# A change to a kernel

A Trainium2 kernel in Tile. Each change is traced through the code before it is run; then its result is given, and at the end why.

## The inputs

From the reference program:

~~~python
D_MODEL = 1024
BATCH = 1
SEQ = 1024
DEPTH = 2
SC_GROUPS = 8
SC_WIDTH = 512
SC_WIDTH_CONV = 3
CF_GROUPS = 8
CF_WIDTH = 512
CF_WIDTH_CONV = 31
EV_IN = 3 * SC_WIDTH + 2 * CF_WIDTH
EV_OUT_IN = SC_WIDTH + CF_WIDTH
LRU_HEADS = 8
LRU_WIDTH = 512
LRU_BLOCK = LRU_WIDTH // LRU_HEADS
LRU_CONV = 4
LRU_C = 8.0
DIL_PATTERNS = ((128, 1), (512, 4), (2048, 16))
N_DIL_GROUPS = len(DIL_PATTERNS)
DIL_HEADS = 4
DIL_HEAD_DIM = 64
DIL_OUT = DIL_HEADS * DIL_HEAD_DIM
DIL_QKV = N_DIL_GROUPS * DIL_OUT
ATTN_BLOCK = 128
OD_IN = 2 * LRU_WIDTH + 3 * DIL_QKV
OD_OUT_IN = LRU_WIDTH + DIL_OUT
D_FF = 2816
FFN_CONV = 3
N_EVEN = (DEPTH + 1) // 2
N_ODD = DEPTH // 2
EPS = 1e-6
kernel_name = "hybrid_conv_lru_dilated_trunk"
_drawn_inputs = setup_inputs
def setup_inputs(seed: int = 0) -> dict:
    key = jax.random.key(seed)
    ks = iter(jax.random.split(key, 40))
    f32 = jnp.float32
    def nrm(shape, fan_in):
        return jax.random.normal(next(ks), shape, f32) * (fan_in ** -0.5)
    def gain(shape):
        return 1.0 + 0.05 * jax.random.normal(next(ks), shape, f32)
    def bias(shape):
        return 0.01 * jax.random.normal(next(ks), shape, f32)
    u = jax.random.uniform(next(ks), (N_ODD, LRU_WIDTH), f32, minval=0.9, maxval=0.999)
    a0 = u ** (1.0 / LRU_C)
    lam = jnp.log(a0) - jnp.log1p(-a0)
    return {
        "x": jax.random.normal(next(ks), (BATCH, SEQ, D_MODEL), f32),
        "mix_norm_g": gain((DEPTH, D_MODEL)),
        "ffn_norm_g": gain((DEPTH, D_MODEL)),
        "ev_w_in": nrm((N_EVEN, D_MODEL, EV_IN), D_MODEL),
        "ev_sc_conv_w": nrm((N_EVEN, SC_WIDTH_CONV, SC_WIDTH), SC_WIDTH_CONV),
        "ev_cf_conv_w": nrm((N_EVEN, CF_WIDTH_CONV, CF_WIDTH), CF_WIDTH_CONV),
        "ev_cf_conv_b": bias((N_EVEN, CF_WIDTH)),
        "ev_cf_ln_g": gain((N_EVEN, CF_WIDTH)),
        "ev_cf_ln_b": bias((N_EVEN, CF_WIDTH)),
        "ev_w_out": nrm((N_EVEN, EV_OUT_IN, D_MODEL), EV_OUT_IN),
        "od_w_in": nrm((N_ODD, D_MODEL, OD_IN), D_MODEL),
        "od_lru_conv_w": nrm((N_ODD, LRU_CONV, LRU_WIDTH), LRU_CONV),
        "od_lru_conv_b": bias((N_ODD, LRU_WIDTH)),
        "od_lru_wa": nrm((N_ODD, LRU_HEADS, LRU_BLOCK, LRU_BLOCK), LRU_BLOCK),
        "od_lru_ba": bias((N_ODD, LRU_WIDTH)),
        "od_lru_wx": nrm((N_ODD, LRU_HEADS, LRU_BLOCK, LRU_BLOCK), LRU_BLOCK),
        "od_lru_bx": bias((N_ODD, LRU_WIDTH)),
        "od_lru_lam": lam,
        "od_q_norm_g": gain((N_ODD, DIL_HEAD_DIM)),
        "od_k_norm_g": gain((N_ODD, DIL_HEAD_DIM)),
        "od_w_out": nrm((N_ODD, OD_OUT_IN, D_MODEL), OD_OUT_IN),
        "ffn_w_gate": nrm((DEPTH, D_MODEL, D_FF), D_MODEL),
        "ffn_w_up": nrm((DEPTH, D_MODEL, D_FF), D_MODEL),
        "ffn_conv_w": nrm((DEPTH, FFN_CONV, D_FF), FFN_CONV),
        "ffn_conv_b": bias((DEPTH, D_FF)),
        "ffn_w_down": nrm((DEPTH, D_FF, D_MODEL), D_FF),
    }
def setup_inputs(seed=0):
    import zlib
    import numpy as np
    out = dict(_drawn_inputs(seed))
    spreads = {}
    factors = {'ev_cf_conv_b': 4.472,
     'ev_cf_ln_b': 8.0,
     'od_lru_conv_b': 2.811,
     'od_lru_ba': 64.0,
     'od_lru_bx': 55.104,
     'od_q_norm_g': 8.0,
     'od_k_norm_g': 8.0,
     'ffn_conv_b': 8.0}
    for name, (base, spread) in spreads.items():
        noise = np.random.default_rng([zlib.crc32(name.encode()), seed]).standard_normal(out[name].shape)
        drawn = base * np.exp(spread * noise) if base else spread * noise
        out[name] = __import__('jax').numpy.asarray(drawn.astype(out[name].dtype))
    for name, factor in factors.items():
        out[name] = (out[name] * factor).astype(out[name].dtype)
    return out
~~~

## The kernel

This version passes the check below. Parts that the changes do not touch are left out, as marked.

~~~python
import math
from contextlib import ExitStack
import numpy as np
import concourse.bass as bass
import concourse.tile as tile
from concourse import mybir
from concourse._compat import with_exitstack
F32 = mybir.dt.float32
F32R = mybir.dt.float32r
AF = mybir.ActivationFunctionType
ALU = mybir.AluOpType
AX = mybir.AxisListType
P = 128
D = 1024
S = 1024
NT = S // P
KD = D // P
EPS = 1e-6
NEG = -1.0e30
DFF = 2816
NF = DFF // P
DIL = ((128, 1), (512, 4), (2048, 16))
NH = 4
DH = 64
_C = {}
# ... lines 26 to 33 left out
NPAR = _n
U_EVIN, U_EVOUT = 0, 20
U_F = (28, 28 + 66 + 26 + 6)
U_LRU = 28 + 66
U_QKV = U_LRU + 8
U_ODOUT = U_QKV + 18
NU = U_F[1] + 66
@with_exitstack
def trunk(ctx, tc, x, wpk, par, wgate, masks, ident, out):
    nc = tc.nc
    cpool = ctx.enter_context(tc.tile_pool(name="cpool", bufs=1))
    hpool = ctx.enter_context(tc.tile_pool(name="hpool", bufs=8))
    xpool = ctx.enter_context(tc.tile_pool(name="xpool", bufs=1))
    npool = ctx.enter_context(tc.tile_pool(name="npool", bufs=1))
    wpool = ctx.enter_context(tc.tile_pool(name="wpool", bufs=4))
    rpool = ctx.enter_context(tc.tile_pool(name="rpool", bufs=2))
    dpool = ctx.enter_context(tc.tile_pool(name="dpool", bufs=1, space=bass.MemoryType.DRAM))
    uid = [0]
    def nm(s):
        uid[0] += 1
        return f"{s}_{uid[0]}"
    def h_tile():
        return hpool.tile([P, 4, 512], F32R, tag="hT", name=nm("hT"))
    def g_tile(dt=F32):
        return E["g"].tile([P, 1024], dt, tag="g", name=nm("g"))
    def x_tile(slot, a=4, b=512):
        return xpool.tile([P, a, b], F32, tag=f"x{slot}", name=nm("x"))
    class X:
        def __init__(self, at):
            self.slots = at, at + 1
            self.t = [x_tile(i) for i in self.slots]
        def c(self, c, n=1):
            a = self.t[c // 4]
            return a[:, c % 4, :] if n == 1 else a[:, c % 4:c % 4 + n, :]
    E = {}
    def e_tile(dt=F32):
        return E["e"].tile([P, 1024], dt, tag="e", name=nm("e"))
    def mm_tile():
        return E["mm"].tile([P, 1024], F32, tag="mm", name=nm("mm"))
    def tr_tile(shape):
        return E["tr"](shape)
    def open_g(st):
        E["g"] = st.enter_context(tc.tile_pool(name=nm("gp"), bufs=8, reuse_waits="tile"))
    def open_e(st):
        E["e"] = st.enter_context(tc.tile_pool(name=nm("ep"), bufs=7, reuse_waits="tile"))
        E["t"] = lambda: e_tile()[:, 0:512]
    def t_tile():
        return E["t"]()
    def open_side(st):
        for key, bufs in (("hy", 2), ("r2", 2), ("tp", 2)):
            E[key] = st.enter_context(tc.tile_pool(name=nm(key + "p"), bufs=bufs, side="right", reuse_waits="tile"))
        E["t"] = lambda: E["tp"].tile([P, 512], F32, tag="tp", name=nm("tp"))
    def open_gate(st):
        for key, bufs in (("s", 6), ("ts", 4)):
            E[key] = st.enter_context(tc.tile_pool(name=nm(key + "p"), bufs=bufs, side="left", reuse_waits="tile"))
        open_tr(st, 2)
    def open_down(st):
        E["rd"] = st.enter_context(tc.tile_pool(name=nm("rdp"), bufs=8, side="left", reuse_waits="tile"))
        E["ud"] = st.enter_context(
            tc.tile_pool(name=nm("udp"), bufs=2, space=bass.MemoryType.PSUM, reuse_waits="tile"))
        E["tr"] = lambda shape: E["ud"].tile(shape, F32, tag="ud", name=nm("ud"))
    def hy_tile():
        return E["hy"].tile([P, 4, 512], F32R, tag="hy", name=nm("hy"))
    def hw_tile():
        return wpool.tile([P, 4, 512], F32R, tag="w", name=nm("w"))
    def u_tile():
        return E["u"].tile([P, 512], F32, tag="u", name=nm("u"))
    def open_psum(st, mm_bufs, tr_bufs):
        E["mm"] = st.enter_context(
            tc.tile_pool(name=nm("mmp"), bufs=mm_bufs, space=bass.MemoryType.PSUM, reuse_waits="tile"))
        open_tr(st, tr_bufs)
    def open_tr(st, tr_bufs):
        trp = st.enter_context(
            tc.tile_pool(name=nm("trp"), bufs=tr_bufs, space=bass.MemoryType.PSUM, reuse_waits="tile"))
        E["tr"] = lambda shape: trp.tile(shape, F32, tag="tr", name=nm("tr"))
    idt = cpool.tile([P, P], F32, name="idt")
    parm = cpool.tile([P, NPAR], F32, name="parm")
    msk = cpool.tile([P, 3, P], F32, name="msk")
    one1 = cpool.tile([P, P], F32, name="one1")
    nhalf = cpool.tile([P, 8], F32, name="nhalf")
    ecst = cpool.tile([P, 4], F32, name="ecst")
# ... lines 115 to 120 left out
    def raw_tile():
        return rpool.tile([P, 1024], F32, tag="raw", name=nm("raw"))
    def fetch(u):
        raw = raw_tile()
        nc.sync.dma_start(raw, wpk[u])
        return raw
    def w_pair():
        t = hw_tile().rearrange("p (a b) c -> p a (b c)", b=2)
        return t[:, 0, :], t[:, 1, :]
    last_lo = [None]
    def split(raw, alloc, parts=(slice(0, 1024),)):
        hi, lo = w_pair() if alloc is None else (alloc(), alloc())
        for p in parts:
            nc.scalar.copy(hi[:, p], raw[:, p])
            last_lo[0] = nc.vector.tensor_sub(lo[:, p], raw[:, p], hi[:, p].bitcast(F32))
        return hi, lo
    def load_w(u, alloc=None):
        raw = raws.pop(u) if u in raws else fetch(u)
        return split(raw, alloc, cuts) if u == U_EVIN else split(raw, alloc)
    xs = [X(2 * hf) for hf in range(2)]
# ... lines 141 to 148 left out
        hf, c = i // 4, 2 * (i % 4)
# ... lines 150 to 158 left out
    def pc(name, i=0):
        c = _C[name] + i
        return parm[:, c:c + 1]
    xscr = [dpool.tile([2, P, KD, 512], F32, name=f"xscr{i}") for i in range(3)]
    fscr = [dpool.tile([NF // 2, 7, P, 512], F32, name=f"fscr{i}") for i in range(2)]
    vscr = dpool.tile([2, S, 256], F32, name="vscr")
    ascr = dpool.tile([2, S, 8], F32, name="ascr")
    oscr = dpool.tile([2, P, 1024], F32, name="oscr")
    class Pair:
        def __init__(self):
            self.t = [[h_tile() for _ in range(2)] for _ in range(2)]
        def hi(self, k):
            return self.t[0][k // 4][:, k % 4, :]
        def lo(self, k):
            return self.t[1][k // 4][:, k % 4, :]
    def mm(o, l, r, st, sp):
        nc.tensor.matmul(o, lhsT=l, rhs=r, start=st, stop=sp)
    def colvec(sm, nt, scale):
        pv = tr_tile([P, nt])
        for T in range(nt):
            mm(pv[:, T:T + 1], sm[:, T * P:(T + 1) * P], one1[:, 0:1], True, True)
        rs = cpool.tile([P, nt], F32, tag=f"rs{nt}", bufs=4, name=nm("rs"))
        nc.vector.tensor_scalar(rs, pv, scale, EPS, ALU.mult, ALU.add)
        nc.gpsimd.tensor_tensor(rs, rs, nhalf[:, :nt], ALU.pow)
        return rs
    def diag(dg, rs, nt):
        for T in range(nt):
            nc.scalar.activation(dg[:, T * P:(T + 1) * P], idt, AF.Identity, scale=rs[:, T:T + 1])
    class Norm:
        def __init__(self, n, xs):
            self.n, self.xs, self.acc, self.rs, self.dg, self.br = n, xs, {}, {}, {}, None
        def gain(self, c):
            return pc("ng", 8 * self.n + c)
        def stat(self, hf, c):
            xk = self.xs[hf].c(c)
            if hf not in self.acc:
                self.acc[hf] = npool.tile([P, 512], F32, tag="acc", name=nm("acc"))
                nc.scalar.activation(self.acc[hf], xk, AF.Square)
            else:
                sq = t_tile()
                nc.scalar.activation(sq, xk, AF.Square)
                nc.vector.tensor_add(self.acc[hf], self.acc[hf], sq)
        def prep(self, hf):
            self.rs[hf] = rs = colvec(self.acc[hf], 4, 1.0 / D)
            self.dg[hf] = t_tile()
            diag(self.dg[hf], rs, 4)
        def spread(self, hf):
            ps = tr_tile([P, 512])
            mm(ps, one1, self.dg[hf][:, 0:512], True, True)
            if self.br is None:
                self.br = npool.tile([P, 1024], F32, tag="br", name=nm("br"))
            nc.scalar.copy(self.br[:, hf * 512:(hf + 1) * 512], ps)
        def part(self, hi, lo, src, scale=None):
            if scale is None:
                nc.scalar.copy(hi, src)
                nc.vector.tensor_sub(lo, src, hi.bitcast(F32))
            else:
                nc.scalar.activation(hi, src, AF.Identity, scale=scale)
                nc.vector.scalar_tensor_tensor(lo, src, scale, hi.bitcast(F32), ALU.mult, ALU.subtract)
    class Plain(Norm):
        def __init__(self, n, xs):
            super().__init__(n, xs)
            self.hT = [Pair(), None]
        def put(self, hf, c):
            if self.hT[hf] is None:
                self.hT[hf] = Pair()
            h = self.hT[hf]
            self.part(h.hi(c), h.lo(c), self.xs[hf].c(c), self.gain(c))
    class Fast(Norm):
        def __init__(self, n, xs):
            super().__init__(n, xs)
            self.op = {}
        def tiles(self, name):
            if name not in self.op:
                a = {"T1": hy_tile, "T2": hw_tile, "T3": hw_tile}.get(name, h_tile)
                self.op[name] = (a(), a())
            return self.op[name]
        def split(self, name, k, src, scale=None):
            hi, lo = self.tiles(name)
            self.part(hi[:, k, :], lo[:, k, :], src, scale)
        def put0(self, c):
            self.split("B11" if c < 4 else "B21", c % 4, self.xs[0].c(c), self.gain(c))
        def put1(self):
            x0, x1 = self.xs[0].c, self.xs[1].c
            for k in range(4):
                t1 = x1(k)
                self.stat(1, k)
                nc.vector.tensor_sub(t1, t1, x0(k))
                nc.scalar.activation(t1, t1, AF.Identity, scale=self.gain(k))
                self.split("T1", k, t1)
            yield
            for k in range(4):
                t2 = x1(k)
                nc.vector.scalar_tensor_tensor(t2, x1(4 + k), self.gain(4 + k), t2, ALU.mult, ALU.subtract)
                self.split("T2", k, t2)
            yield
            for k in range(4):
                self.split("B22", k, x1(4 + k), self.gain(4 + k))
                self.stat(1, 4 + k)
            yield
            for k in range(4):
                t3 = x0(k)
                nc.vector.scalar_tensor_tensor(t3, t3, self.gain(k), x1(k), ALU.mult, ALU.subtract)
                self.split("T3", k, t3)
            yield
            for k in range(4):
                t4 = x0(4 + k)
                nc.vector.scalar_tensor_tensor(t4, t4, self.gain(4 + k), x1(k), ALU.mult, ALU.subtract)
                self.split("T4", k, t4)
            yield
    def in_part(ps, w, hT, hf, hook):
        wh, wl = w
        h = hT[hf]
        o = ps[:, hf * 512:(hf + 1) * 512]
        for k in range(KD):
            hook(k)
            c = slice(k * P, (k + 1) * P)
            mm(o, wh[:, c], h.hi(k), k == 0, False)
            mm(o, wl[:, c], h.hi(k), False, False)
            mm(o, wh[:, c], h.lo(k), False, k == KD - 1)
    def in_full(ps, w, hT):
        wh, wl = w
        for k in range(KD):
            c = slice(k * P, (k + 1) * P)
            for hf in range(2):
                o = ps[:, hf * 512:(hf + 1) * 512]
                mm(o, wh[:, c], hT[hf].hi(k), k == 0, False)
                mm(o, wh[:, c], hT[hf].lo(k), False, False)
            for hf in range(2):
                o = ps[:, hf * 512:(hf + 1) * 512]
                mm(o, wl[:, c], hT[hf].hi(k), False, k == KD - 1)
    def in_first(units, norm, hooks):
        pss, ws = [], []
        for hf in range(2):
            for i, u in enumerate(units):
                if hf == 0:
                    ws.append(load_w(u))
                    pss.append(mm_tile())
                in_part(pss[i], ws[i], norm.hT, hf, lambda k: hooks.get((hf, i, k), lambda: None)())
        return pss
    def in_unit(u, hT):
        w = load_w(u)
        ps = mm_tile()
        in_full(ps, w, hT)
        return ps
    def out_pair(xs, hf, cp, parts):
        ps = mm_tile()
        n = len(parts)
        t = slice(hf * 512, (hf + 1) * 512)
        for i, ((ah, al), (wh, wl)) in enumerate(parts):
            for cc in range(2):
                c = slice((2 * cp + cc) * P, (2 * cp + cc + 1) * P)
                o = ps[:, cc * 512:(cc + 1) * 512]
                mm(o, wh[:, c], ah[:, t], i == 0, False)
                mm(o, wh[:, c], al[:, t], False, False)
                mm(o, wl[:, c], ah[:, t], False, i == n - 1)
        xv = xs[hf].c(2 * cp, 2)
        nc.vector.tensor_add(xv, xv, ps.rearrange("p (a b) -> p a b", a=2))
    def conv_rest(t, src, ws, n):
        for j in range(1, n):
            nc.vector.scalar_tensor_tensor(t[:, j:], src[:, :S - j], ws(n - 1 - j), t[:, j:], ALU.mult, ALU.add)
    def rows4():
        t = [h_tile().rearrange("p (a b) c -> p a (b c)", b=2) for _ in range(2)]
        return [t[j // 2][:, j % 2, :] for j in range(4)]
    def r_tile():
        return g_tile(F32R)
    def spill(xs, n):
        def f(hf, c):
            nc.sync.dma_start(xscr[n][hf, :, c, :], xs[hf].c(c))
        return f
    def early_gate(layer, f, alloc=None):
        raw = fetch(U_F[layer] + 2 * f)
        return (raw,) + split(raw, alloc)
    class Weights:
        def __init__(self, u, early=None):
            self.made = {}
            if early is None:
                gate = fetch(u)
            else:
                gate, hi, lo = early
                for name, c in (("A11", slice(0, 512)), ("A12", slice(512, 1024))):
                    self.made[name] = (hi[:, c], lo[:, c])
            up = E["r2"].tile([P, 1024], F32, tag="r2", name=nm("r2"))
            nc.sync.dma_start(up, wpk[u + 1])
            self.s = {"A11": gate[:, 0:512], "A12": gate[:, 512:1024],
                      "A21": up[:, 0:512], "A22": up[:, 512:1024]}
        SUMS = {"S1": ("A21", "A22", ALU.add), "S2": ("S1", "A11", ALU.subtract),
                "S4": ("A12", "S2", ALU.subtract), "S3": ("A21", "A11", ALU.subtract)}
        def get(self, name):
            if name not in self.s:
                a, b, op = self.SUMS[name]
                self.s[name] = E["ts"].tile([P, 512], F32, tag="ts", name=nm("ts"))
                nc.vector.tensor_tensor(self.s[name], self.s[a], self.s[b], op)
            if name in self.made:
                return self.made.pop(name)
            w = E["s"].tile([P, 2, 512], F32R, tag="s", name=nm("s"))
            nc.scalar.copy(w[:, 0, :], self.s[name])
            nc.vector.tensor_sub(w[:, 1, :], self.s[name], w[:, 0, :].bitcast(F32))
            return w[:, 0, :], w[:, 1, :]
    def product(bank, w, b, first):
        (wh, wl), (bh, bl) = w, b
        for k in range(4):
            c = slice(k * P, (k + 1) * P)
            for j, (l, r) in enumerate(((wh[:, c], bh), (wh[:, c], bl), (wl[:, c], bh))):
                nc.tensor.matmul(bank, lhsT=l, rhs=r[:, k, :], start=first and k + j == 0,
                                 stop=k == 3 and j == 2, skip_group_check=True)
    def gate_up(layer, f, norm, w, slots):
        w, op = w or Weights(U_F[layer] + 2 * f), norm.op
        X, Y, Z = u_tile(), u_tile(), u_tile()
        lo, hi = slice(0, 512), slice(512, 1024)
        v, late = {}, []
        def evac(fn):
            late.append(fn) if f < 2 else fn()
        def flush():
            while late:
                late.pop(0)()
        def first():
            wa = x_tile(slots[0])
            v["g"], v["s5"], v["s1"] = wa[:, 0:2, :].rearrange("p a b -> p (a b)"), wa[:, 2, :], wa[:, 3, :]
            nc.scalar.copy(v["s1"], X)
        def gate():
            wb = x_tile(slots[1])
            v["t"], v["d"] = wb[:, 0:2, :].rearrange("p a b -> p (a b)"), wb[:, 2, :]
            g, t = v["g"], v["t"]
            nc.vector.tensor_mul(g, g, norm.br)
            nc.scalar.activation(t, g, AF.Identity, bias=pc(f"fb{layer}", f), scale=pc(f"fw{layer}", 44 + f))
            conv_rest(t, g, lambda i: pc(f"fw{layer}", 22 * i + f), 3)
            nc.scalar.activation(t, t, AF.Silu)
            nc.vector.tensor_mul(t, t, norm.br)
        product(X, w.get("A11"), op["B11"], True)
        evac(first)
# ... lines 390 to 393 left out
        product(Z, w.get("S1"), op["T1"], True)
        evac(lambda: nc.scalar.copy(v["s5"], Z))
        yield
        flush()
# ... lines 398 to 413 left out
        product(X, w.get("A22"), op["T4"], False)
        fs = fscr[layer][f // 2]
        nc.vector.tensor_mul(a[:, hi], t[:, hi], s5)
        if f % 2 == 0:
# ... lines 418 to 432 left out
    def down(layer, xin, make, between):
        NK = NF // 2
        steps = [(l, k) for l in range(4) for k in range(NK)]
        kp, raw, ops = {}, {}, {}
        hk = {}
        def keep(k):
            if k not in kp:
                if k < 2:
                    hk[k] = h_tile().bitcast(F32)
                    kp[k] = hk[k][:, 0:2, :]
                else:
                    q = -(k // 2)
                    if q not in hk:
                        hk[q] = h_tile().bitcast(F32)
                    kp[k] = hk[q][:, 2 * (k % 2):2 * (k % 2) + 2, :]
            return kp[k]
        def load(i):
            l, k = steps[i]
            u = U_F[layer] + 44 + 2 * k
            fs = fscr[layer][k]
            def rd():
                return E["rd"].tile([P, 2, 512], F32, tag="rd", name=nm("rd"))
            def rr():
                return rpool.tile([P, 2, 512], F32, tag="raw", name=nm("raw"))
            def acts(j):
                b = hk[i][:, 2:4, :] if i < 2 else rr() if i < 4 else rd()
                nc.sync.dma_start(b, fs[j:j + 2].rearrange("s p c -> p s c"))
                return b
            if l == 0:
                w = keep(k)
                nc.sync.dma_start(w, wpk[u:u + 2, :, 0:512].rearrange("u p c -> p u c"))
                raw[i] = (w, acts(0))
            elif l == 1:
                w = rd()
                nc.sync.dma_start(w, wpk[u:u + 2, :, 512:1024].rearrange("u p c -> p u c"))
                raw[i] = (w, acts(2))
            elif l == 2:
                w = rd()
                nc.sync.dma_start(w[:, 0, :], wpk[u, :, 512:1024])
# ... lines 472 to 477 left out
        def operands(i):
            l, k = steps[i]
            r, kt = list(raw.pop(i)), kp[k]
            if l == 1:
# ... lines 482 to 484 left out
                nc.vector.tensor_sub(kt[:, 1, :], w[:, 1, :], kt[:, 1, :])
            elif l == 2:
                nc.vector.tensor_sub(kt[:, 0, :], kt[:, 0, :], r[0][:, 0, :])
                r[0] = kt
            al = h_tile if i == 0 else hy_tile if i % 3 == 1 else hw_tile
            hi, lo = al(), al()
            for j, src in enumerate(r):
                c = slice(2 * j, 2 * j + 2)
                nc.scalar.copy(hi[:, c, :], src)
                nc.vector.tensor_sub(lo[:, c, :], src, hi[:, c, :].bitcast(F32))
            ops[i] = (hi, lo)
        LA, LO = 4, 2
# ... lines 497 to 502 left out
        yield
        xs, done = [X(2 * hf) for hf in range(2)], None
        for hf, h in ((1, 0), (0, 0), (0, 1), (1, 1)):
            for c in (4 * h, 4 * h + 2):
                nc.sync.dma_start(xs[hf].c(c, 2), xin[hf, :, c:c + 2, :])
        M = 4
        bx = [E["tr"]([P, 512]) if m < 2 else u_tile() for m in range(M)]
        bz = [u_tile() for _ in range(M)]
        def times(bank, o, w, b, first):
            hi, lo = o
            for m in range(M):
                c = slice(m * P, (m + 1) * P)
                for j, (l, r) in enumerate(((hi, hi), (hi, lo), (lo, hi))):
                    nc.tensor.matmul(bank[m], lhsT=l[:, w, c], rhs=r[:, b, :], start=first and j == 0,
                                     stop=j == 2, skip_group_check=True)
        def to_x(hf, c, bank, op=ALU.add):
            v = xs[hf].c(c)
            nc.vector.tensor_tensor(v, v, bank, op)
        operands(1)
        for i, (l, k) in enumerate(steps):
# ... lines 523 to 527 left out
            if l == 3:
                if k == 3:
                    between(done)
                times(bz, o, 0, 1, k == 0)
            else:
# ... lines 533 to 538 left out
            if l == 0:
                for m in range(M):
                    to_x(1, m, bx[m])
                for m in range(M):
                    to_x(1, m, bz[m])
            elif l == 1:
                for m in range(M):
                    to_x(0, m, bx[m])
                for m in range(M):
                    to_x(0, 4 + m, bz[m], ALU.subtract)
            elif l == 2:
                done = make(xs)
                for m in range(M):
                    to_x(0, m, bz[m], ALU.subtract)
                    done(0, m)
                for m in range(M):
                    to_x(0, 4 + m, bx[m])
                    done(0, 4 + m)
                for m in range(M):
                    to_x(1, 4 + m, bx[m])
            else:
                for m in range(M):
                    done(1, m)
                for m in range(M):
                    to_x(1, 4 + m, bz[m], ALU.subtract)
                    done(1, 4 + m)
        yield
    def ffn(layer, norm, xin, make, between, st, early):
        st2 = ExitStack()
        E["u"] = st.enter_context(
            tc.tile_pool(name=nm("up"), bufs=6, space=bass.MemoryType.PSUM, reuse_waits="tile"))
        open_gate(st2)
        w = [Weights(U_F[layer] + 2 * f, early[f]) for f in range(2)]
        more = norm.put1()
        next(more)
        next(more)
        (l0, h0), (l1, h1) = norm.xs[0].slots, norm.xs[1].slots
        slots = (h1, h0), (l0, l1)
        gen = {f: gate_up(layer, f, norm, w[f] if f < 2 else None, slots[f % 2]) for f in range(NF)}
        order = [0, 0, 1, 1, 0, 1, 0, 0, 0, 1, 0, 1, 1]
        for f in range(2, NF):
            order += [f, f - 1] + [f] * 5
        order.append(NF - 1)
        for n, f in enumerate(order):
            if n in (5, 7, 9):
                next(more)
            elif n == 8:
                norm.prep(1)
            elif n == 10:
                norm.spread(1)
            next(gen[f])
            if n == len(order) - 6:
                d = down(layer, xin, make, between)
                next(d)
            elif n == len(order) - 3:
                next(d)
        st2.close()
        st3 = ExitStack()
        open_down(st3)
        next(d)
        st3.close()
        st.close()
    def mixer0(xs, norm, hooks):
        hT = norm.hT
        us, taps, ptaps = [], [], []
        NPT = 9
        def cf_evac(j, pa, pg):
            sg, t = e_tile(), g_tile()
            nc.vector.tensor_mul(sg, norm.br, pg)
            nc.scalar.activation(sg, sg, AF.Sigmoid)
            nc.vector.tensor_mul(sg, sg, norm.br)
            nc.vector.tensor_mul(t, sg, pa)
            u = e_tile()
            nc.scalar.activation(u, t, AF.Identity, bias=pc("cfb", j), scale=pc("cfw", 4 * 30 + j))
            us.append(u)
            def dve(s):
                return lambda: nc.vector.scalar_tensor_tensor(
                    u[:, s:], t[:, :S - s], pc("cfw", 4 * (30 - s) + j), u[:, s:], ALU.mult, ALU.add)
            box = {}
            def pool(s):
                def f():
                    w = pc("cfw", 4 * (30 - s) + j)
                    if s == 1:
                        box["a"] = g_tile()
                        nc.vector.memset(box["a"][:, 0:1], 0.0)
                        nc.scalar.activation(box["a"][:, 1:], t[:, :S - 1], AF.Identity, scale=w)
                    else:
                        tmp = e_tile()
                        nc.scalar.activation(tmp[:, s:], t[:, :S - s], AF.Identity, scale=w)
                        nc.gpsimd.dma_start(box["a"][:, s:], tmp[:, s:], accum_op=ALU.add)
                return f
# ... lines 630 to 632 left out
        def run(n, m):
            for _ in range(min(m, len(ptaps))):
                ptaps.pop(0)()
            for _ in range(min(n, len(taps))):
                taps.pop(0)()
# ... lines 638 to 651 left out
        for j in range(4):
            u = U_EVIN + 8 + 3 * j
            pcv = in_unit(u, hT)
            c = e_tile()
            nc.vector.tensor_mul(c, norm.br, pcv)
            nc.vector.tensor_mul(c, c, norm.br)
            run(6, 3)
            px = in_unit(u + 1, hT)
# ... lines 660 to 662 left out
            conv_rest(t, c, lambda i: pc("scw", 4 * i + j), 3)
            nc.vector.tensor_mul(t, t, norm.br)
            run(6, 3)
            pb = in_unit(u + 2, hT)
            nc.vector.tensor_mul(t, t, pb)
            ysc.append(split(t, r_tile))
            run(6, 3)
        run(1000, 1000)
        parts = [(ysc[k], load_w(U_EVOUT + k)) for k in range(4)]
        def out_sc(i):
            out_pair(xs, i // 4, i % 4, parts)
        def colsum(on, sm):
            ps = mm_tile()
            for hf in range(2):
                s = slice(hf * 512, (hf + 1) * 512)
                mm(ps[:, s], on, sm[:, s], True, True)
            return ps
# ... lines 680 to 705 left out
        for j in range(4):
            nc.vector.tensor_mul(us[j], us[j], pr)
            nc.scalar.activation(us[j], us[j], AF.Silu, bias=pc("lnb", j), scale=pc("lng", j))
            nc.scalar.copy(vh[j], us[j])
            nc.vector.tensor_sub(vl[j], us[j], vh[j].bitcast(F32))
            ycf.append((vh[j], vl[j]))
# ... lines 712 to 714 left out
    def lru(norm):
        hT = norm.hT
        lam = parm[:, _C["lam"]:_C["lam"] + 4]
        sp = cpool.tile([P, 4], F32, name="sp")
        ab = cpool.tile([P, 4], F32, name="ab")
        z = cpool.tile([P, 4], F32, name="zz")
        z2 = cpool.tile([P, 4], F32, name="z2")
        nc.vector.scalar_tensor_tensor(ab, lam, -1.0, lam, ALU.mult, ALU.min)
        nc.gpsimd.tensor_tensor(ab, ecst, ab, ALU.pow)
        nc.vector.tensor_scalar(z, ab, 2.0, None, ALU.add)
        nc.vector.reciprocal(z, z)
        nc.vector.tensor_mul(z, z, ab)
        nc.vector.tensor_mul(z2, z, z)
        nc.vector.tensor_scalar(sp, z2, 1.0 / 17.0, 1.0 / 15.0, ALU.mult, ALU.add)
        for n in (13, 11, 9, 7, 5, 3, 1):
            nc.vector.tensor_mul(sp, sp, z2)
            nc.vector.tensor_scalar(sp, sp, 1.0 / n, None, ALU.add)
        nc.vector.tensor_mul(sp, sp, z)
        nc.vector.tensor_scalar(ab, lam, -1.0, 0.0, ALU.mult, ALU.max)
        nc.vector.scalar_tensor_tensor(sp, sp, 2.0, ab, ALU.mult, ALU.add)
        nc.vector.tensor_scalar(sp, sp, 4.0, None, ALU.mult)
        graw = raw_tile()
        nc.sync.dma_start(graw, wgate)
        gh, gl = split(graw, lambda: e_tile(F32R))
        xca, ra = ([t[:, j, :] for t in (x_tile(i, 2, 1024), x_tile(i + 1, 2, 1024)) for j in range(2)] for i in (0, 2))
        def conv(j, px):
            xc = xca[j]
            xb = e_tile()
            nc.vector.tensor_mul(xb, norm.br, px)
            nc.scalar.activation(xc, xb, AF.Identity, bias=pc("lrb", j), scale=pc("lrw", 12 + j))
            conv_rest(xc, xb, lambda i: pc("lrw", 4 * i + j), 4)
            return xc, split(xc, lambda: e_tile(F32R))
# ... lines 747 to 764 left out
        def recip(r, ix, rc):
            for q in range(4):
                s = slice(q * 256, (q + 1) * 256)
                nc.vector.tensor_scalar(rc[:, s], r[:, s], 1.0, None, ALU.add)
                nc.vector.reciprocal(rc[:, s], rc[:, s])
        def scan(r, ix, rc):
            nc.scalar.activation(r, r, AF.Sqrt)
            nc.vector.scalar_tensor_tensor(r, r, 2.0, rc, ALU.mult, ALU.mult)
            nc.gpsimd.tensor_mul(ix, ix, r)
            nc.vector.tensor_scalar(rc, rc, 2.0, -1.0, ALU.mult, ALU.add)
            nc.vector.tensor_tensor_scan(r, rc, ix, 0.0, ALU.mult, ALU.add)
            return r
# ... lines 777 to 796 left out
    def attention(ys, norm1, st):
        hT = norm1.hT
        sp_ = st.enter_context(tc.tile_pool(name="attsb", bufs=2, reuse_waits="tile"))
        pS = st.enter_context(tc.tile_pool(name="pS", bufs=2, space=bass.MemoryType.PSUM, reuse_waits="tile"))
        pT_ = st.enter_context(tc.tile_pool(name="pT", bufs=2, space=bass.MemoryType.PSUM, reuse_waits="tile"))
        pM = st.enter_context(tc.tile_pool(name="pM", bufs=2, space=bass.MemoryType.PSUM, reuse_waits="tile"))
        def small(shape, tag, bufs=4, dt=F32):
            return sp_.tile(shape, dt, tag=tag, bufs=bufs, name=nm(tag))
        def pt_tile(shape):
            return pT_.tile(shape, F32, tag="pt", name=nm("pt"))
        def project(g, which, consume):
# ... lines 808 to 810 left out
            for tt in range(4):
                ps = pM.tile([P, 2, 256], F32, tag="pm", name=nm("pq"))
                for q in range(2):
                    T = 2 * tt + q
# ... lines 815 to 831 left out
        def undefer():
            while defer:
                defer.pop(0)()
        def rstd(T):
            return norm1.rs[T // 4][:, T % 4:T % 4 + 1]
        def scaled(tt, dv, ps):
            for q in range(2):
                nc.scalar.activation(dv[:, q, :], ps[:, q, :], AF.Identity, scale=rstd(2 * tt + q))
# ... lines 840 to 856 left out
                def turn():
                    qf = qn.rearrange("p a b -> p (a b)")
                    tp = pt_tile([P, 2, 2, P])
                    for pr in range(2):
                        for q in range(2):
                            nc.tensor.transpose(
                                tp[:, pr, q, :], qf[:, q * 256 + pr * P:q * 256 + (pr + 1) * P], idt)
                    for pr in range(2):
                        src = tp[:, pr].rearrange("p q t -> p (q t)").rearrange("p (i r) -> p r i", r=d)
                        n = 256 // d
                        dv = dst[pr].rearrange("p (r i) -> p r i", r=d)[:, :, tt * n:(tt + 1) * n]
                        nc.scalar.activation(dv, src, AF.Identity, scale=gcol)
# ... lines 869 to 872 left out
            def consume(tt, ps):
                if g == 0:
                    dv = dst[tt // 2].rearrange("p (b c) -> p b c", c=256)[:, 2 * (tt % 2):2 * (tt % 2) + 2, :]
                    scaled(tt, dv, ps)
                else:
                    vs = small([P, 2, 256], "k2", 3)
                    scaled(tt, vs, ps)
                    nc.sync.dma_start(
                        vscr[g - 1, tt * 256:(tt + 1) * 256, :].rearrange("(q p) c -> p q c", p=P), vs)
# ... lines 882 to 895 left out
        def qkv(g, box):
            box["v"] = [g_tile(), g_tile()]
            box["k"], box["q"] = ([t[:, 0, :], t[:, 1, :]] for t in (x_tile(g % 2 * 2, 2, 1024), x_tile(g % 2 * 2 + 1, 2, 1024)))
            yield from v_proj(g, box["v"])
            yield from qk_proj(g, 1, box["k"])
            yield from qk_proj(g, 0, box["q"])
        def blocks(g):
            d = DIL[g][1]
            L = S // d
            if g == 2:
                return [(m * P, 1) for m in range(8)]
            return [(r * L + b * P, 2 if b else 1) for r in range(d) for b in range(L // P)]
        def attend(g, box, bi, consume):
# ... lines 909 to 911 left out
            def scores():
                sc = t["sc"] = pS.tile([P, 2, 2, 256], F32, tag="S", name=nm("S"))
# ... lines 914 to 937 left out
            def turn():
                sm = t["sm"]
                pT = t["pT"] = small([P, 2, 4, P], "pT", 2)
                for kk in range(nk):
                    tp = pt_tile([P, 4, P])
                    for h in range(NH):
                        nc.tensor.transpose(tp[:, h, :], sm[:, h, kk * P:(kk + 1) * P], idt)
                    if kk == 0:
                        nc.scalar.copy(pT[:, kk], tp)
                    else:
                        nc.vector.tensor_copy(pT[:, kk], tp)
            def values():
                o = t["sc"][:, 0]
                pT = t["pT"]
                for pr in range(2):
                    for kk in range(nk):
                        vb = bi - (nk - 1) + kk
                        for hh in range(2):
                            c = (vb % 4) * 256 + (2 * pr + hh) * DH
                            mm(o[hh * 64:(hh + 1) * 64, pr, 0:P], vs[vb // 4][:, c:c + DH], pT[:, kk, 2 * pr + hh, :],
                               kk == 0, kk == nk - 1)
                return consume(bi, t["res"], o[:, :, 0:P], pT)
            return scores, turn, values
        qgs = cpool.tile([P, 1], F32, name="qgs")
        nc.vector.tensor_scalar(qgs, pc("qg"), DH ** -0.5, None, ALU.mult)
        def keep_att(g):
            d = DIL[g][1]
            ot = [npool.tile([P, 2, 512], F32, tag="br", name=nm("ot")), small([P, 2, 512], "ot", 1)]
# ... lines 966 to 980 left out
        def run(gen, n=1):
            for _ in range(n):
                if next(gen, 0) == 0:
                    return False
            return True
# ... lines 986 to 1010 left out
        xs = {}
        def reload(hf, after):
            xs[hf] = X(2 - 2 * hf)
            for i, t in enumerate(xs[hf].t):
                nc.vector.tensor_copy(t[:, 0:4:2, 0:1].rearrange("p a b -> p (a b)"), after[:, 2 * i:2 * i + 2])
            for c in range(0, KD, 2):
                nc.sync.dma_start(xs[hf].c(c, 2), xscr[1][hf, :, c:c + 2, :])
        yh, yl = rows4(), rows4()
        for j in range(4):
            nc.scalar.copy(yh[j], ys[j])
            nc.vector.tensor_sub(yl[j], ys[j], yh[j].bitcast(F32))
        reload(0, last)
# ... lines 1023 to 1026 left out
        R = {}
        def fetch_R(T):
            R[T] = small([P, 2, 8], "R", 3)
            nc.sync.dma_start(R[T], ascr[:, T * P:(T + 1) * P, :].rearrange("g p c -> p g c"))
        at = {}
        def combine(bi, res, o, pT):
            rg = R[bi]
            oc = small([P, 2, P], "oc", 2)
            nc.scalar.copy(oc, o)
            M = small([P, 4], "M")
            nc.vector.tensor_max(M, rg[:, 0, 0:4], rg[:, 1, 0:4])
# ... lines 1038 to 1048 left out
            wf = pT.rearrange("p a b c -> p (a b c)")[:, 0:768]
            nc.scalar.copy(wf.rearrange("p (g d) -> p g d", d=DH),
                           e.rearrange("p g h -> p (g h)").unsqueeze(2).broadcast_to([P, 12, DH]))
            if bi % 4 == 0:
                at[bi // 4] = [r_tile().rearrange("p (a b) -> p a b", a=2) for _ in range(2)]
            ah, al = at[bi // 4]
            def turn():
# ... lines 1056 to 1064 left out
                nc.vector.tensor_add(vs[0], vs[0], oc)
                nc.scalar.copy(ah[:, :, t], vs[0])
                nc.vector.tensor_sub(al[:, :, t], vs[0], ah[:, :, t].bitcast(F32))
            return turn
        def lru_part(ps, hf, c, last):
            t = slice(hf * 512, (hf + 1) * 512)
            cs = slice(c * P, (c + 1) * P)
            for i, ((ah, al), (wh, wl)) in enumerate(plru):
                mm(ps, wh[:, cs], ah[:, t], i == 0, False)
                mm(ps, wh[:, cs], al[:, t], False, False)
                mm(ps, wl[:, cs], ah[:, t], False, last and i == 3)
        def att_part(ps, hf, c, first):
            cs = slice(c * P, (c + 1) * P)
            ah, al = at[hf]
            for i, (wh, wl) in enumerate(patt):
                mm(ps, wh[:, cs], ah[:, i, :], first and i == 0, False)
                mm(ps, wh[:, cs], al[:, i, :], False, False)
                mm(ps, wl[:, cs], ah[:, i, :], False, i == 1)
        def to_x(hf, c, ps):
            nc.vector.tensor_add(xs[hf].c(c), xs[hf].c(c), ps)
        def bank(name):
            return pM.tile([P, 512], F32, tag="pm", name=nm(name))
        def out_lru(hf, c):
            ps = bank("pl")
            lru_part(ps, hf, c, True)
            to_x(hf, c, ps)
        def out_att(hf, c):
            ps = bank("pa")
            att_part(ps, hf, c, True)
            to_x(hf, c, ps)
        norm = Fast(3, xs)
        keep = spill(xs, 2)
        E["tr"] = pt_tile
        E["t"] = lambda: small([P, 512], "k2", 3)
# ... lines 1099 to 1108 left out
        for n in range(10):
# ... lines 1110 to 1112 left out
            if n == 3:
                patt = [load_w(U_ODOUT + 4 + k, r_tile) for k in range(2)]
            if n == 8:
                reload(1, nmx[7])
# ... lines 1117 to 1125 left out
            if n >= 6:
                for _, _, c in f:
                    keep(0, c)
                    norm.stat(0, c)
                    norm.put0(c)
            if n >= 1:
                tn[n - 1] = att[n - 1][2]()
            if n >= 2:
                tn[n - 2]()
        norm.prep(0)
        two = [pS.tile([P, 2, 512], F32, tag="S", name=nm("po")) for _ in range(2)]
        banks = [two[0][:, 0, :], two[0][:, 1, :], bank("po"), bank("po"), two[1][:, 0, :], two[1][:, 1, :]]
        for c in range(6):
            lru_part(banks[c], 1, c, False)
            if c == 1:
                tn[7]()
            elif c == 2:
                norm.spread(0)
                early = [early_gate(1, f) for f in range(2)]
        for c in range(KD):
            if c < 6:
# ... lines 1147 to 1151 left out
            to_x(1, c, ps)
            keep(1, c)
        return norm, early
    norm = Plain(0, xs)
    for hf in range(2):
        for c in range(KD):
            norm.put(hf, c)
    for c in range(KD):
        norm.stat(0, c)
    def second():
        norm.spread(0)
        for c in range(KD):
            norm.stat(1, c)
    parts = mixer0(xs, norm, {(0, 2, 4): lambda: norm.prep(0), (1, 0, 0): second,
                              (1, 1, 4): lambda: norm.prep(1), (1, 2, 2): lambda: norm.spread(1)})
    ste.close()
    st = ExitStack()
    open_side(st)
    norm2 = Fast(2, xs)
    keep = spill(xs, 0)
    for hf in range(2):
        for cp in range(4):
            out_pair(xs, hf, cp, parts)
            if (hf, cp) == (0, 1):
                early = [early_gate(0, f, r_tile) for f in range(2)]
            elif (hf, cp) == (1, 1):
                norm2.prep(0)
            elif (hf, cp) == (1, 2):
                norm2.spread(0)
            for c in (2 * cp, 2 * cp + 1):
                keep(hf, c)
                if hf == 0:
                    norm2.stat(0, c)
                    norm2.put0(c)
    stp.close()
    stw.close()
    box = {}
    def to_mixer1(xs):
        n, keep = Plain(1, xs), spill(xs, 1)
        box["n"] = n
        def f(hf, c):
            keep(hf, c)
            n.stat(hf, c)
            n.put(hf, c)
        return f
    def between0(done):
        box["n"].prep(0)
        box["n"].spread(0)
    ffn(0, norm2, xscr[0], to_mixer1, between0, st, early)
    norm = box["n"]
    stw, ste = ExitStack(), ExitStack()
    open_g(stw)
    open_e(ste)
    open_psum(ste, 3, 2)
    ys = lru(norm)
    ste.close()
    st = ExitStack()
    norm, early = attention(ys, norm, st)
    st.close()
    stw.close()
    def to_out(xs):
        return lambda hf, c: nc.sync.dma_start(out[hf, :, c, :], xs[hf].c(c))
    st = ExitStack()
    open_side(st)
    ffn(1, norm, xscr[2], to_out, lambda done: None, st, early)
def _stationary(w):
    k, n = w.shape
    return w.reshape(k // P, P, n // P, P).transpose(2, 1, 0, 3).reshape(n // P, P, k)
def _moving(w):
    return w.reshape(w.shape[0] // P, P, w.shape[1])
def _chan(v):
    v = v.reshape(-1, v.shape[-1] // P, P)
    return v.transpose(2, 0, 1).reshape(P, -1)
def _pack(a):
# ... lines 1226 to 1231 left out
    units += list(_moving(a["ev_w_out"][0]))
    def ffn(l):
        g, u = _stationary(a["ffn_w_gate"][l]), _stationary(a["ffn_w_up"][l])
        r = []
        for f in range(NF):
            r += [g[f], u[f]]
        return r + list(_moving(a["ffn_w_down"][l]))
    units += ffn(0)
    w = a["od_w_in"][0]
    units += list(_stationary(w[:, :1024]))
# ... lines 1242 to 1246 left out
    units += list(_moving(a["od_w_out"][0]))
    units += ffn(1)
    wpk = np.stack(units)
    par = np.concatenate(
        [_chan(a["mix_norm_g"]), _chan(a["ffn_norm_g"]), _chan(a["ev_sc_conv_w"][0]), _chan(a["ev_cf_conv_w"][0]), _chan(a["ev_cf_conv_b"]),
         _chan(a["ev_cf_ln_g"]), _chan(a["ev_cf_ln_b"]), _chan(a["od_lru_conv_w"][0]),
         _chan(a["od_lru_conv_b"]), _chan(a["od_lru_ba"]), _chan(a["od_lru_bx"]), _chan(a["od_lru_lam"]),
         np.tile(a["od_q_norm_g"][0], 2)[:, None], np.tile(a["od_k_norm_g"][0], 2)[:, None],
# ... lines 1255 to 1261 left out
    wg = wg.reshape(P, 1024)
    q = np.arange(P)[:, None]
    k = np.arange(P)[None, :]
    m = np.zeros((P, 3, P), np.float32)
    m[:, 0] = np.where(k >= q, 0.0, NEG)
# ... lines 1267 to 1271 left out
def kernel(**inputs):
# ... lines 1273 to 1277 left out
    for name, a in packed.items():
        a = np.ascontiguousarray(a)
        arrays[f"in_{name}_dram"] = a
        args.append(nc.dram_tensor(f"in_{name}_dram", a.shape, F32, kind="ExternalInput").ap())
    args.append(nc.dram_tensor("out_0_dram", (2, P, KD, 512), F32, kind="ExternalOutput").ap())
# ... lines 1283 to 1287 left out
~~~

## The check

Each version is built for the chip and then run in the instruction-level simulator with its race detector on. The run must end, and the outputs must be finite and agree with the reference within bounds. A version can fail by a data race, a semaphore race, a deadlock, NaN or inf, wrong values, a read of memory that it has not written, or a refusal by the build. The simulator fills memory that was never written with NaN and refuses most reads of bytes that still belong to an earlier tile. Tile gives a tile its slot at its first write; tiles of one tag take their slots in the order in which the code first writes them, while other ready work may be reordered; a deadlock over slots is found when the kernel is built.

## Change 1, to the kernel above

~~~diff
--- before.py
+++ after.py
@@ -192,12 +192,18 @@
         def stat(self, hf, c):
             xk = self.xs[hf].c(c)
             if hf not in self.acc:
-                self.acc[hf] = npool.tile([P, 512], F32, tag="acc", name=nm("acc"))
+                self.acc[hf] = self.sums(hf)
                 nc.scalar.activation(self.acc[hf], xk, AF.Square)
             else:
                 sq = t_tile()
                 nc.scalar.activation(sq, xk, AF.Square)
                 nc.vector.tensor_add(self.acc[hf], self.acc[hf], sq)
+        def sums(self, hf):
+            return npool.tile([P, 512], F32, tag="acc", name=nm("acc"))
+        def rows(self):
+            if self.br is None:
+                self.br = npool.tile([P, 1024], F32, tag="br", name=nm("br"))
+            return self.br
         def prep(self, hf):
             self.rs[hf] = rs = colvec(self.acc[hf], 4, 1.0 / D)
             self.dg[hf] = t_tile()
@@ -205,9 +211,7 @@
         def spread(self, hf):
             ps = tr_tile([P, 512])
             mm(ps, one1, self.dg[hf][:, 0:512], True, True)
-            if self.br is None:
-                self.br = npool.tile([P, 1024], F32, tag="br", name=nm("br"))
-            nc.scalar.copy(self.br[:, hf * 512:(hf + 1) * 512], ps)
+            nc.scalar.copy(self.rows()[:, hf * 512:(hf + 1) * 512], ps)
         def part(self, hi, lo, src, scale=None):
             if scale is None:
                 nc.scalar.copy(hi, src)
@@ -228,6 +232,8 @@
         def __init__(self, n, xs):
             super().__init__(n, xs)
             self.op = {}
+        def sums(self, hf):
+            return self.rows()[:, 512:1024] if hf else super().sums(hf)
         def tiles(self, name):
             if name not in self.op:
                 a = {"T1": hy_tile, "T2": hw_tile, "T3": hw_tile}.get(name, h_tile)
@@ -563,14 +569,15 @@
                     to_x(1, 4 + m, bz[m], ALU.subtract)
                     done(1, 4 + m)
         yield
-    def ffn(layer, norm, xin, make, between, st, early):
+    def ffn(layer, norm, xin, make, between, st, early, more=None):
         st2 = ExitStack()
         E["u"] = st.enter_context(
             tc.tile_pool(name=nm("up"), bufs=6, space=bass.MemoryType.PSUM, reuse_waits="tile"))
         open_gate(st2)
         w = [Weights(U_F[layer] + 2 * f, early[f]) for f in range(2)]
-        more = norm.put1()
-        next(more)
+        if more is None:
+            more = norm.put1()
+            next(more)
         next(more)
         (l0, h0), (l1, h1) = norm.xs[0].slots, norm.xs[1].slots
         slots = (h1, h0), (l0, l1)
@@ -1169,20 +1176,21 @@
     open_side(st)
     norm2 = Fast(2, xs)
     keep = spill(xs, 0)
-    for hf in range(2):
-        for cp in range(4):
-            out_pair(xs, hf, cp, parts)
-            if (hf, cp) == (0, 1):
-                early = [early_gate(0, f, r_tile) for f in range(2)]
-            elif (hf, cp) == (1, 1):
-                norm2.prep(0)
-            elif (hf, cp) == (1, 2):
-                norm2.spread(0)
-            for c in (2 * cp, 2 * cp + 1):
-                keep(hf, c)
-                if hf == 0:
-                    norm2.stat(0, c)
-                    norm2.put0(c)
+    more = norm2.put1()
+    for hf, cp in ((0, 0), (0, 1), (1, 0), (1, 1), (0, 2), (0, 3), (1, 2), (1, 3)):
+        out_pair(xs, hf, cp, parts)
+        if (hf, cp) == (0, 1):
+            early = [early_gate(0, f, r_tile) for f in range(2)]
+        for c in (2 * cp, 2 * cp + 1):
+            keep(hf, c)
+            if hf == 0:
+                norm2.stat(0, c)
+                norm2.put0(c)
+        if (hf, cp) == (0, 2):
+            next(more)
+        elif (hf, cp) == (1, 2):
+            norm2.prep(0)
+    norm2.spread(0)
     stp.close()
     stw.close()
     box = {}
@@ -1197,7 +1205,7 @@
     def between0(done):
         box["n"].prep(0)
         box["n"].spread(0)
-    ffn(0, norm2, xscr[0], to_mixer1, between0, st, early)
+    ffn(0, norm2, xscr[0], to_mixer1, between0, st, early, more)
     norm = box["n"]
     stw, ste = ExitStack(), ExitStack()
     open_g(stw)
~~~

### Trace

1. Hunks in order.
   - `stat` gets its accumulator from `self.sums(hf)`. The base `sums` is the old `acc` tile, and `rows()` is the old lazy creation of `br`. `spread` writes `self.rows()[:, hf*512:...]`.
   - `Fast.sums` returns `self.rows()[:, 512:1024]` for hf=1 and an `acc` tile for hf=0.
   - `ffn` takes `more`. It makes the generator and runs its first step only when none is passed.
   - The loop over `out_pair` is reordered. Step one of `put1` runs after (0,2), `prep(0)` after (1,2), and `spread(0)` after the loop. `more` is passed to the first `ffn`.
   - Tags touched include `acc`, `br`, `hT`, `hy`, `mm`, `tp`, `tr`, `rs4`, x slots 0 to 3. No shape or pool size changes.

2. Names and operands. `rows` and `sums` are new, and `more` is new as an argument of `ffn`; `rows4` is a different name. `Fast.sums` calls `super().sums(hf)` inside the class, which resolves to `Norm.sums`. The new accumulator is an F32 slice of 512 columns on 128 partitions in SBUF. It is written by ScalarE (`AF.Square`), updated by VectorE, and read as `lhsT` through `sm[:, T*P:(T+1)*P]`, T=0..3, so columns 512 to 1023 of `br`. Engines and memory are the same as with the old tile, and 128-column stationary slices still fit.

3. Do the two users of `br[:, 512:1024]` collide? For hf=1 the sequence is: eight `stat(1, c)` calls, then `prep(1)`, then `spread(1)`.
   - The first call writes with `nc.scalar.activation(self.acc[hf], xk, AF.Square)`; calls 2 to 8 add `sq`.
   - `stat(1,0..3)` come in `put1` step one and `stat(1,4..7)` in step three, run at n=5.
   - `prep(1)` at n=8 reads all 512 columns by matmul into `pv`.
   - `spread(1)` at n=10 overwrites the columns from `ps`. That copy depends on the matmul over `dg[1]`, which depends on `rs`, which depends on `pv`, so every accumulator read precedes it by data; Tile also tracks the overlap on the same tile.
   - After n=10 nothing reads `acc[1]`.

4. Could a gate read `norm.br` while the upper half holds sums of squares? `gate()` does `nc.vector.tensor_mul(g, g, norm.br)` over 1024 columns. The upper half received its correct values only at n=10 before the change, and still does. `order`, the n==8 and n==10 branches and `evac` with its `late` list are unchanged. Lines 398 to 413, where some evacuations sit, are left out, but their position relative to n=10 does not move. A gate before n=10 would have met a wrong half in the earlier version as well; the point of use is therefore not shifted by the diff.

5. Who owns the one `br` slot at its earlier first write? `npool` has `bufs=1`. Norm 0's `br` is read in `mixer0` (`cf_evac`, the `c` and `t` products), all written before the loop. Norm 2's `br` is now first written by `stat(1,0)` at the fifth trip; no other `br` tile is first written between. Its next owner is `box["n"].br` in `between0`, inside `down`, after all gates. In layer 1, `keep_att` takes tag `br` for `ot`, then `norm.spread(0)` at c==2 creates norm 3's `br` before `ffn` calls `put1`. There `rows()` returns the existing tile and no second slot is asked for.

6. The `acc` slot. Norm 2's `acc[0]` is now live from (0,0) to `prep(0)` after (1,2). `stat(1,0)` runs before `prep(0)`. With the old shared tag this order would have asked for a second `acc` slot while the first was still to be read; `Fast.sums` sends hf=1 to `br`, so only one `acc` tile is live. In `Plain`, the order stat(0), prep(0), stat(1) in layer 0's mixer and in `to_mixer1` is untouched.

7. Data for T1, run by hand. Trips: (0,0) gives x0 chunks 0,1; (0,1) gives x0 2,3; (1,0) gives x1 0,1; (1,1) gives x1 2,3; (0,2) gives x0 4,5, then `next(more)`.
   - For k=0..3 it does `stat(1,k)`, then `tensor_sub(t1, t1, x0(k))`, gain, split. x1(0..3) and x0(0..3) are final by trip four.
   - The remaining trips (0,3), (1,2), (1,3) write x0 6,7 and x1 4..7. Those lie in `t[1]` of each `X`, so no later `out_pair` adds into an altered chunk.

8. Does the spill still save unaltered x1? `keep(1,c)` for c=0..3 is issued in trips three and four, before `t1` is overwritten in trip five. The DMA reads the tile and the subtraction writes it, a write after read that Tile orders with the DMA's completion. `stat(1,k)` also reads before the subtraction within each k. x0(0..3) are only read by T1; T3 alters them later, in `ffn`.

9. `prep(0)` after (1,2): `stat(0,c)` for c=0..7 ended in trip six, so the sum over 1024 channels is complete. `dg[0]` takes a `tp` slot of two. Between it and `spread(0)` come only (1,3) and its spills, so no `t_tile` is asked for meanwhile. Both `tr` tiles are used before `stp.close()`, as `spread(0)` stands above it. Each `tr` tile is written and evacuated with no second one held.

10. Slots for the earlier T1. `hy` has two slots, hi and lo, opened by `open_side(st)` before the loop, and no other `hy` tile precedes T1. `sq` for k=1..3 uses `tp`, freed by each add. T1 takes no `h_tile` or `hw_tile`, so the four weight slots held by `parts` are not contended; T2, which takes `hw_tile`, stays in `ffn`.
    Could `hy` bytes belong to a closed pool's tile still read by the last `out_pair`? Where `vh` and `vl` live is on left-out lines. `reuse_waits="tile"` puts a wait on such reuse, and `out_pair(1,2)` and (1,3) need nothing from T1. A cycle would need VectorE to be placed on T1's `lo` ahead of the PSUM adds; the scheduler may place other ready work first. The printed lines show no cycle.

11. Generator count. `put1` yields five times: T1, T2, B22, T3, T4. Layer 0: one `next` in the loop, one in `ffn`, three at n=5,7,9, total five. Layer 1: `more is None`, so two in `ffn` plus three. The first trip's B11 and the sixth trip's B21 keep their allocation order. `early_gate` stays after (0,1), with the same two raw slots and four `r_tile`s.

12. PSUM. `out_pair` opens one `mm` tile per call with one `start` per 512-column half, each half one 2 KiB bank. The PSUM page of the Trainium skill says the first matmul's flag clears only the bank it writes, on the quadrants it writes, so reordering pairs disturbs no other group.

13. Weighing. The riskiest new access is the sum of squares in `br[:, 512:1024]`; it closes because `spread(1)`'s copy depends on `prep(1)`'s read through `rs` and `dg`. The second is the early overwrite of x1(0..3), closed by the pair order and by `keep` preceding `next(more)`. The residual doubt is the placement of left-out tiles against `hy`. The forecast is a pass.

Verdict before the run: it passes the check (chance of passing: 87 in 100).

### Result

The version passed the check.

## Why change 1 passed

A near version deadlocked:

~~~text
DeadlockException: Deadlock detected!
Tile r2_293_2591 (needed by I-2592, InstDMACopy from kernel.py::342) is waiting for a slot of tag 'r2' of pool 'r2p_205' (bufs=2); all of that tag's slots are held by r2_248_2271, r2_249_2273.
Tile acc_228_2116 (needed by I-2117, InstActivation from kernel.py::196) is waiting for a slot of tag 'acc' of pool 'npool' (bufs=1); all of that tag's slots are held by acc_208_1958.
Tile tp_233_2138 (needed by I-2139, InstActivation from kernel.py::199) is waiting for a slot of tag 'tp' of pool 'tpp_206' (bufs=2); all of that tag's slots are held by tp_231_2124, tp_232_2131.
[cut]
~~~

From that version to this one:

~~~diff
--- before.py
+++ after.py
@@ -193,5 +193,5 @@
             xk = self.xs[hf].c(c)
             if hf not in self.acc:
-                self.acc[hf] = npool.tile([P, 512], F32, tag="acc", name=nm("acc"))
+                self.acc[hf] = self.sums(hf)
                 nc.scalar.activation(self.acc[hf], xk, AF.Square)
             else:
@@ -199,4 +199,10 @@
                 nc.scalar.activation(sq, xk, AF.Square)
                 nc.vector.tensor_add(self.acc[hf], self.acc[hf], sq)
+        def sums(self, hf):
+            return npool.tile([P, 512], F32, tag="acc", name=nm("acc"))
+        def rows(self):
+            if self.br is None:
+                self.br = npool.tile([P, 1024], F32, tag="br", name=nm("br"))
+            return self.br
         def prep(self, hf):
             self.rs[hf] = rs = colvec(self.acc[hf], 4, 1.0 / D)
@@ -206,7 +212,5 @@
             ps = tr_tile([P, 512])
             mm(ps, one1, self.dg[hf][:, 0:512], True, True)
-            if self.br is None:
-                self.br = npool.tile([P, 1024], F32, tag="br", name=nm("br"))
-            nc.scalar.copy(self.br[:, hf * 512:(hf + 1) * 512], ps)
+            nc.scalar.copy(self.rows()[:, hf * 512:(hf + 1) * 512], ps)
         def part(self, hi, lo, src, scale=None):
             if scale is None:
@@ -229,4 +233,6 @@
             super().__init__(n, xs)
             self.op = {}
+        def sums(self, hf):
+            return self.rows()[:, 512:1024] if hf else super().sums(hf)
         def tiles(self, name):
             if name not in self.op:
~~~

The easiest place to break is the accumulator. `npool` has `bufs=1`, and `put1`'s first step now runs after pair (0,2). It therefore calls `stat(1, k)` before `prep(0)`, placed after (1,2), has read `acc[0]`.

`return self.rows()[:, 512:1024] if hf else super().sums(hf)` keeps this legal: half 1 takes no second `acc` slot. Its sums sit in the columns that `spread(1)` overwrites only after `prep(1)`, through `pv`, `rs` and `dg`, has read them.

The near version still wrote `npool.tile(... tag="acc" ...)` for both halves. Its message names the pair: `acc_228_2116` waits while `acc_208_1958` holds the only slot. The `tp` line is the other half of the loop: squares already in `tp_231_2124` and `tp_232_2131` wait to be added into the unplaced accumulator, so `tp_233_2138` finds no slot. The `r2` wait likely follows too. The printed order closes the loop: `stat(0, 6)` and `stat(0, 7)`, in pair (0,3), ask for their `tp` tiles after `tp_233_2138`, so `acc[0]` is never completed and `prep(0)` cannot read it and free `acc_208_1958`.

The deciding rule, one live tile per slot, comes from the code's `bufs=1` and the message. The deadlock was found while building, so no program reached a chip.

The trace in hindsight. Step 6 decided it: it saw that "the old shared tag" would need a second `acc` slot, and the near version's message names that slot. Step 3 closed the cost of the cure, the shared `br` columns.

Step 11 is false in "the sixth trip's B21": `put0` takes B21 at c=4, in pair (0,2), the fifth trip. The allocation order it defends still holds.

Step 10's "four weight slots held by `parts`" and its doubt over `vh` and `vl` rest on left-out lines of `mixer0`; step 4 leaned on left-out evacuations in `gate_up`. The pass settles the doubt about a cycle over `hy` in this build.

To carry over. When a change starts the second half's running sum before the first half's has been read, check the tag's `bufs`; if the sum is moved into another live tile, check that its last read precedes that tile's real write by data.
